# A change to a kernel

A Trainium2 kernel in Tile. Each change is traced through the code before it is run; then its result is given, and at the end why.

## The inputs

From the reference program:

~~~python
D_MODEL = 1024
BATCH = 1
SEQ = 2048
DEPTH = 2
N_MIXERS = 2
N_LAYERS_A = (DEPTH + 1) // 2
N_LAYERS_B = DEPTH // 2
MIX_WIDTH = D_MODEL
CONV_WIDTH = 3
CONV_GROUPS = 8
POOL_WINDOWS = (2, 4, 8, 16)
N_POOL_GROUPS = len(POOL_WINDOWS)
POOL_GROUP_DIM = MIX_WIDTH // N_POOL_GROUPS
PLE_DIM = 256
EPS = 1e-6
kernel_name = "hybrid_shortconv_pool_ple_trunk"
_drawn_inputs = setup_inputs
def setup_inputs(seed: int = 0) -> dict:
    key = jax.random.key(seed)
    ks = jax.random.split(key, 16)
    f32 = jnp.float32
    E, D, G = MIX_WIDTH, D_MODEL, POOL_GROUP_DIM
    nrm = lambda k, shape, fan_in: jax.random.normal(k, shape, f32) * (fan_in ** -0.5)
    gain = lambda k, shape: 1.0 + 0.02 * jax.random.normal(k, shape, f32)
    return {
        "x": jax.random.normal(ks[0], (BATCH, SEQ, D), f32),
        "p": jax.random.normal(ks[1], (DEPTH, BATCH, SEQ, PLE_DIM), f32),
        "norm_mix": gain(ks[2], (DEPTH, D)),
        "a_w_in": nrm(ks[3], (N_LAYERS_A, D, 4 * E), D),
        "a_w_conv": nrm(ks[4], (N_LAYERS_A, CONV_WIDTH, E), CONV_WIDTH),
        "a_w_out": nrm(ks[5], (N_LAYERS_A, E, D), E),
        "b_w_in": nrm(ks[6], (N_LAYERS_B, D, 2 * E), D),
        "b_w_grp": nrm(ks[7], (N_LAYERS_B, N_POOL_GROUPS, G, G), G),
        "b_scale": gain(ks[8], (N_LAYERS_B, E)),
        "b_w_out": nrm(ks[9], (N_LAYERS_B, E, D), E),
        "ple_norm": gain(ks[10], (DEPTH, D)),
        "ple_w_gate": nrm(ks[11], (DEPTH, D, D), D),
        "ple_w_proj": nrm(ks[12], (DEPTH, PLE_DIM, D), PLE_DIM),
        "final_norm": gain(ks[13], (D,)),
    }
def setup_inputs(seed=0):
    import zlib
    import numpy as np
    out = dict(_drawn_inputs(seed))
    spreads = {}
    factors = {'b_scale': 25.352, 'ple_norm': 29.417, 'final_norm': 7.523}
    for name, (base, spread) in spreads.items():
        noise = np.random.default_rng([zlib.crc32(name.encode()), seed]).standard_normal(out[name].shape)
        drawn = base * np.exp(spread * noise) if base else spread * noise
        out[name] = __import__('jax').numpy.asarray(drawn.astype(out[name].dtype))
    for name, factor in factors.items():
        out[name] = (out[name] * factor).astype(out[name].dtype)
    return out
~~~

## The kernel

This version passes the check below.

~~~python
from contextlib import ExitStack
import concourse.bass as bass
import concourse.tile as tile
from concourse import mybir
from concourse._compat import with_exitstack
from concourse.bass_utils import run_bass_kernel_spmd as _run
from concourse.masks import make_identity
F32 = mybir.dt.float32
F32R = mybir.dt.float32
AF = mybir.ActivationFunctionType
ALU = mybir.AluOpType
P = 128
D = 1024
S = 2048
T = 512
KT = D // P
NCH = S // T
PLE = 256
EPS = 1e-6
WINDOWS = (2, 4, 8, 16)
HALO = 15
G_MIX, G_PLE, G_FIN, C_CONV, C_SCALE, C_INV = 0, 16, 32, 40, 64, 72
NPAR = C_INV + HALO
W_AIN = 0
W_AOUT = 32
W_GATE = (40, 50)
W_BZ = 60
W_BOUT = 68
W_UT = 76
W_GRP = 84
NGRAN = 86
LOOK = 3
@with_exitstack
def trunk_kernel(ctx: ExitStack, tc: tile.TileContext, xT, pT, wts, par, out):
    nc = tc.nc
    const = ctx.enter_context(tc.tile_pool(name="const", bufs=1))
    wring = ctx.enter_context(tc.tile_pool(name="wring", bufs=5))
    wproj = ctx.enter_context(tc.tile_pool(name="wproj", bufs=1))
    rawp = ctx.enter_context(tc.tile_pool(name="rawp", bufs=3))
    acts = ctx.enter_context(tc.tile_pool(name="acts", bufs=16))
    hp = ctx.enter_context(tc.tile_pool(name="hp", bufs=16))
    wk = ctx.enter_context(tc.tile_pool(name="wk", bufs=12))
    st = ctx.enter_context(tc.tile_pool(name="st", bufs=2))
    pm = ctx.enter_context(tc.tile_pool(name="pm", bufs=6, space=bass.MemoryType.PSUM))
    pst = ctx.enter_context(tc.tile_pool(name="pst", bufs=2, space=bass.MemoryType.PSUM))
    dram = ctx.enter_context(tc.tile_pool(name="dram", bufs=1, space=bass.MemoryType.DRAM))
    def wtile(dtype=F32):
        return wk.tile([P, 528], dtype, tag="wk", name="wk")
    par_sb = const.tile([P, NPAR], F32, name="par_sb")
    nc.sync.dma_start(out=par_sb, in_=par)
    def pcol(c):
        return par_sb[:, c:c + 1]
    ident4 = const.tile([P, 4, P], F32, name="ident4")
    for b in range(4):
        make_identity(nc, ident4[:, b, :])
    ones_f = const.tile([P, 1], F32, name="ones_f")
    nc.vector.memset(ones_f, 1.0)
    ones_s = const.tile([P, P], F32, name="ones_s")
    nc.vector.memset(ones_s, 1.0)
    ones_r = const.tile([P, P], F32R, name="ones_r")
    nc.vector.tensor_copy(out=ones_r, in_=ones_s)
    nhalf = const.tile([P, 4], F32, name="nhalf")
    nc.vector.memset(nhalf, -0.5)
    uh = const.tile([P, KT, 2], F32, name="uh")
    nc.vector.memset(uh, 0.0)
    qh = const.tile([P, KT, HALO], F32, name="qh")
    nc.vector.memset(qh, 0.0)
    wcomb = [dram.tile([P, KT, P], F32, name=f"wcomb{j}", tag=f"wcomb{j}") for j in range(KT)]
    def load_granule(key):
        raw = rawp.tile([P, D], F32, tag="raw", name="raw")
        kind, idx = key
        if kind == "comb":
            nc.sync.dma_start(out=raw, in_=wcomb[idx].rearrange("p k e -> p (k e)"))
        elif kind == "p":
            nc.sync.dma_start(out=raw, in_=pT[idx])
        else:
            nc.sync.dma_start(out=raw, in_=wts[idx])
        pool, tag = {"proj": (wproj, "wproj"), "proj2": (wproj, "wproj"), "p": (wproj, "pt")}.get(kind, (wring, "w"))
        w = pool.tile([P, 2, D], F32R, tag=tag, name="w")
        nc.scalar.copy(out=w[:, 0, :], in_=raw)
        nc.vector.tensor_tensor(out=w[:, 1, :], in0=raw, in1=w[:, 0, :].bitcast(F32), op=ALU.subtract)
        return w
    order = [("proj", W_GRP)]
    for g in range(4):
        if g == 2:
            order.append(("proj2", W_GRP + 1))
        order += [("w", W_UT + 2 * g), ("w", W_UT + 2 * g + 1)]
    def gate_order(layer, ch):
        base = W_GATE[layer]
        r = [("p", layer * NCH + ch)]
        for h in range(2):
            r += [("proj2" if h else "proj", base + 8 + h)] + [("w", base + 4 * h + o) for o in range(4)]
        return r
    for ch in range(NCH):
        order += [("w", W_AIN + i) for i in range(32)]
        order += [("w", W_AOUT + i) for i in range(8)]
        order += gate_order(0, ch)
        for j in range(KT):
            order += [("comb", j), ("w", W_BZ + j)]
        order += [("w", W_BOUT + i) for i in range(8)]
        order += gate_order(1, ch)
    loaded = []
    pos = [0]
    def next_granule(key):
        while len(loaded) < len(order) and len(loaded) <= pos[0] + LOOK:
            nk = order[len(loaded)]
            if nk[0] == "proj2" and len(loaded) > pos[0]:
                break
            loaded.append(load_granule(nk))
        assert order[pos[0]] == key, (order[pos[0]], key)
        w = loaded[pos[0]]
        pos[0] += 1
        return w
    def mm(ps, w, col, act, k, first, last):
        wh, wl = w[:, 0, col:col + P], w[:, 1, col:col + P]
        ah, al = act
        nc.tensor.matmul(out=ps, lhsT=wh, rhs=ah, start=first, stop=last)
    def psum():
        return pm.tile([P, T], F32, tag="mm", name="mm")
    def dense(key, a):
        w = next_granule(key)
        ps = psum()
        for k in range(KT):
            mm(ps, w, k * P, (a[k][:, 0, :], a[k][:, 1, :]), k, k == 0, k == KT - 1)
        return ps
    def new_act():
        return acts.tile([P, 2, T], F32R, tag="act", name="act")
    def split_act(y):
        a = new_act()
        nc.scalar.copy(out=a[:, 0, :], in_=y)
        nc.vector.tensor_tensor(out=a[:, 1, :], in0=y, in1=a[:, 0, :].bitcast(F32), op=ALU.subtract)
        return a
    def split_scaled(h, gcol):
        a = new_act()
        nc.scalar.activation(out=a[:, 0, :], in_=h, func=AF.Copy, scale=pcol(gcol))
        nc.vector.scalar_tensor_tensor(out=a[:, 1, :], in0=h, scalar=pcol(gcol), in1=a[:, 0, :].bitcast(F32),
                                       op0=ALU.mult, op1=ALU.subtract)
        return a
    class Stat:
        def __init__(self):
            self.acc = st.tile([P, T], F32, tag="acc", name="acc")
            self.n = 0
        def add(self, h):
            if self.n == 0:
                nc.scalar.activation(out=self.acc, in_=h, func=AF.Square)
            else:
                sq = wtile()
                nc.scalar.activation(out=sq[:, :T], in_=h, func=AF.Square)
                nc.vector.tensor_tensor(out=self.acc, in0=self.acc, in1=sq[:, :T], op=ALU.add)
            self.n += 1
        def finish(self):
            tot = pst.tile([P, T], F32, tag="st", name="tot")
            for b in range(4):
                nc.tensor.matmul(out=tot[:, b:b + 1], lhsT=self.acc[:, b * P:(b + 1) * P], rhs=ones_f,
                                 start=True, stop=True)
            ms = st.tile([P, 4], F32, tag="ms", name="ms")
            nc.vector.tensor_scalar(out=ms, in0=tot[:, 0:4], scalar1=1.0 / D, scalar2=EPS,
                                    op0=ALU.mult, op1=ALU.add)
            r = st.tile([P, 4], F32, tag="r", name="r")
            nc.gpsimd.tensor_tensor(out=r, in0=ms, in1=nhalf, op=ALU.pow)
            rh = st.tile([P, 4], F32R, tag="rh", name="rh")
            nc.vector.tensor_copy(out=rh, in_=r)
            rl = st.tile([P, 4], F32, tag="rl", name="rl")
            nc.vector.tensor_tensor(out=rl, in0=r, in1=rh.bitcast(F32), op=ALU.subtract)
            bc = pst.tile([P, T], F32, tag="st", name="bc")
            for i, src in enumerate((rh.bitcast(F32), rl)):
                dg = st.tile([P, 4, P], F32R, tag="dg", name="dg")
                nc.vector.tensor_tensor(out=dg, in0=ident4, in1=src.unsqueeze(2).to_broadcast([P, 4, P]), op=ALU.mult)
                nc.tensor.matmul(out=bc, lhsT=ones_r, rhs=dg.rearrange("p a b -> p (a b)"),
                                 start=i == 0, stop=i == 1)
            rb = st.tile([P, T], F32, tag="rb", name="rb")
            nc.scalar.copy(out=rb, in_=bc)
            return rb
    def load_x(ch):
        hs = []
        for k in range(KT):
            h = hp.tile([P, T], F32, tag="h", name="h")
            nc.sync.dma_start(out=h, in_=xT[ch, :, k, :])
            hs.append(h)
        return hs
    def norm_in(hs):
        s = Stat()
        for k in range(KT):
            s.add(hs[k])
        rb = s.finish()
        a = []
        for k in range(KT):
            hn = wtile()
            nc.vector.scalar_tensor_tensor(out=hn[:, :T], in0=hs[k], scalar=pcol(G_MIX + k), in1=rb,
                                           op0=ALU.mult, op1=ALU.mult)
            a.append(split_act(hn[:, :T]))
        return a
    def fold(g, wg):
        u = [next_granule(("w", W_UT + 2 * g + c)) for c in range(2)]
        for half in range(2):
            sb = [hp.tile([P, 4, P], F32, tag="h", name="wc") for _ in range(2)]
            for kk in range(4):
                k = half * 4 + kk
                ps = pm.tile([P, 2, P], F32, tag="mm", name="mm")
                for c in range(2):
                    col = ((g % 2) * 2 + c) * PLE
                    mm(ps.rearrange("p a b -> p (a b)"), u[c], k * P,
                       (wg[:, 0, col:col + PLE], wg[:, 1, col:col + PLE]), c, c == 0, c == 1)
                nc.scalar.copy(out=sb[0][:, kk, :], in_=ps[:, 0, :])
                nc.vector.tensor_copy(out=sb[1][:, kk, :], in_=ps[:, 1, :])
            for i in range(2):
                nc.sync.dma_start(out=wcomb[2 * g + i][:, half * 4:half * 4 + 4, :], in_=sb[i])
    def mixer_a(ch, a):
        ys = []
        for j in range(KT):
            c_ps = dense(("w", W_AIN + 4 * j), a)
            c_sb = wtile()
            nc.scalar.copy(out=c_sb[:, :T], in_=c_ps)
            v_ps = dense(("w", W_AIN + 4 * j + 1), a)
            u = wtile()
            nc.vector.tensor_copy(out=u[:, 0:2], in_=uh[:, j, :])
            nc.vector.tensor_tensor(out=u[:, 2:2 + T], in0=v_ps, in1=c_sb[:, :T], op=ALU.mult)
            if ch + 1 < NCH:
                nc.vector.tensor_copy(out=uh[:, j, :], in_=u[:, T:T + 2])
            cv = wtile()
            nc.scalar.activation(out=cv[:, :T], in_=u[:, 0:T], func=AF.Copy, scale=pcol(C_CONV + j))
            for t in (1, 2):
                nc.vector.scalar_tensor_tensor(out=cv[:, :T], in0=u[:, t:t + T], scalar=pcol(C_CONV + 8 * t + j),
                                               in1=cv[:, :T], op0=ALU.mult, op1=ALU.add)
            z_ps = dense(("w", W_AIN + 4 * j + 2), a)
            zs = wtile()
            nc.scalar.activation(out=zs[:, :T], in_=z_ps, func=AF.Sigmoid)
            nc.vector.tensor_tensor(out=zs[:, :T], in0=z_ps, in1=zs[:, :T], op=ALU.mult)
            b_ps = dense(("w", W_AIN + 4 * j + 3), a)
            y = wtile()
            nc.vector.tensor_tensor(out=y[:, :T], in0=b_ps, in1=cv[:, :T], op=ALU.mult)
            nc.vector.tensor_tensor(out=y[:, :T], in0=y[:, :T], in1=zs[:, :T], op=ALU.mult)
            ys.append(split_act(y[:, :T]))
        return ys
    def mixer_b(ch, a, rb):
        ys = []
        for j in range(KT):
            w = WINDOWS[j // 2]
            q_ps = dense(("comb", j), a)
            q = wtile()
            nc.vector.tensor_copy(out=q[:, 0:HALO], in_=qh[:, j, :])
            nc.vector.tensor_tensor(out=q[:, HALO:HALO + T], in0=q_ps, in1=rb, op=ALU.mult)
            if ch + 1 < NCH:
                nc.vector.tensor_copy(out=qh[:, j, :], in_=q[:, T:T + HALO])
            end = HALO + T
            cur, step = q, 1
            while step < w:
                lo = HALO - (w - 2 * step)
                nxt = wtile()
                nc.vector.tensor_tensor(out=nxt[:, lo:end], in0=cur[:, lo:end], in1=cur[:, lo - step:end - step],
                                        op=ALU.add)
                cur, step = nxt, 2 * step
            d = wtile()
            lo = 0
            if ch == 0:
                lo = w - 1
                nc.vector.tensor_tensor(out=d[:, 0:lo], in0=cur[:, HALO:HALO + lo], in1=par_sb[:, C_INV:C_INV + lo],
                                        op=ALU.mult)
                nc.vector.tensor_tensor(out=d[:, 0:lo], in0=d[:, 0:lo], in1=q[:, HALO:HALO + lo], op=ALU.subtract)
            nc.vector.scalar_tensor_tensor(out=d[:, lo:T], in0=cur[:, HALO + lo:end], scalar=1.0 / w,
                                           in1=q[:, HALO + lo:end], op0=ALU.mult, op1=ALU.subtract)
            z_ps = dense(("w", W_BZ + j), a)
            z = wtile()
            nc.vector.tensor_tensor(out=z[:, :T], in0=z_ps, in1=rb, op=ALU.mult)
            sg = wtile()
            nc.scalar.activation(out=sg[:, :T], in_=z[:, :T], func=AF.Sigmoid)
            nc.vector.tensor_tensor(out=z[:, :T], in0=z[:, :T], in1=sg[:, :T], op=ALU.mult)
            nc.vector.scalar_tensor_tensor(out=d[:, :T], in0=d[:, :T], scalar=pcol(C_SCALE + j), in1=z[:, :T],
                                           op0=ALU.mult, op1=ALU.mult)
            ys.append(split_act(d[:, :T]))
        return ys
    def mixer_out(base, ys, hs, layer):
        s = Stat()
        a = []
        for k in range(KT):
            ps = dense(("w", base + k), ys)
            nc.vector.tensor_tensor(out=hs[k], in0=ps, in1=hs[k], op=ALU.add)
            a.append(split_scaled(hs[k], G_PLE + 8 * layer + k))
            s.add(hs[k])
        return a, s.finish()
    def gate(layer, ch, a, hs, rb, next_gain):
        s = Stat()
        nxt = []
        pt = next_granule(("p", layer * NCH + ch))
        base = W_GATE[layer]
        for k in range(KT):
            if k % 4 == 0:
                wp = next_granule(("proj2" if k else "proj", base + 8 + k // 4))
            g_ps = dense(("w", base + k), a)
            p_ps = psum()
            for i in range(2):
                mm(p_ps, wp, ((k % 4) * 2 + i) * P, (pt[:, 0, i * T:(i + 1) * T], pt[:, 1, i * T:(i + 1) * T]),
                   i, i == 0, i == 1)
            t = wtile()
            nc.vector.tensor_tensor(out=t[:, :T], in0=g_ps, in1=rb, op=ALU.mult)
            nc.scalar.activation(out=t[:, :T], in_=t[:, :T], func=AF.Sigmoid)
            nc.vector.tensor_tensor(out=t[:, :T], in0=p_ps, in1=t[:, :T], op=ALU.mult)
            nc.vector.tensor_tensor(out=hs[k], in0=hs[k], in1=t[:, :T], op=ALU.add)
            if next_gain is not None:
                nxt.append(split_scaled(hs[k], next_gain + k))
            s.add(hs[k])
        return nxt, s
    hs = load_x(0)
    a = norm_in(hs)
    wg = next_granule(("proj", W_GRP))
    fold(0, wg)
    fold(1, wg)
    wg = next_granule(("proj2", W_GRP + 1))
    fold(2, wg)
    fold(3, wg)
    for ch in range(NCH):
        ys = mixer_a(ch, a)
        a, rb = mixer_out(W_AOUT, ys, hs, 0)
        a, s = gate(0, ch, a, hs, rb, G_MIX + 8)
        rb = s.finish()
        ys = mixer_b(ch, a, rb)
        a, rb = mixer_out(W_BOUT, ys, hs, 1)
        if ch + 1 < NCH:
            nhs = load_x(ch + 1)
            na = norm_in(nhs)
        _, s = gate(1, ch, a, hs, rb, None)
        rb = s.finish()
        for k in range(KT):
            nc.vector.scalar_tensor_tensor(out=hs[k], in0=hs[k], scalar=pcol(G_FIN + k), in1=rb,
                                           op0=ALU.mult, op1=ALU.mult)
            nc.sync.dma_start(out=out[ch, :, k, :], in_=hs[k])
        if ch + 1 < NCH:
            hs, a = nhs, na
def kernel(x, p, norm_mix, a_w_in, a_w_conv, a_w_out, b_w_in, b_w_grp, b_scale, b_w_out,
           ple_norm, ple_w_gate, ple_w_proj, final_norm):
    import numpy as np
    import concourse.bacc as bacc
    (x, p, norm_mix, a_w_in, a_w_conv, a_w_out, b_w_in, b_w_grp, b_scale, b_w_out,
     ple_norm, ple_w_gate, ple_w_proj, final_norm) = (
        np.asarray(t) for t in (x, p, norm_mix, a_w_in, a_w_conv, a_w_out, b_w_in, b_w_grp, b_scale, b_w_out,
                                ple_norm, ple_w_gate, ple_w_proj, final_norm))
    def chunks(t, nk):
        return t.reshape(NCH, T, nk, P).transpose(0, 3, 2, 1)
    def granules(w):
        n = w.shape[1] // P
        return w.reshape(KT, P, n, P).transpose(2, 1, 0, 3).reshape(n, P, D)
    xT = chunks(x[0], KT)
    pT = np.stack([chunks(p[i, 0], 2) for i in range(2)]).reshape(2 * NCH, P, 2 * T)
    ain = granules(a_w_in[0]).reshape(4, KT, P, D)
    parts = [ain[[1, 2, 3, 0]].transpose(1, 0, 2, 3).reshape(32, P, D), granules(a_w_out[0])]
    for i in range(2):
        proj = ple_w_proj[i].reshape(2, P, 2, 4, P).transpose(2, 1, 3, 0, 4).reshape(2, P, D)
        parts += [granules(ple_w_gate[i]), proj]
    parts += [granules(b_w_in[0][:, D:]), granules(b_w_out[0])]
    parts += [b_w_in[0][:, :D].T.reshape(KT, P, D),
              b_w_grp[0].reshape(2, 2, 2, P, 256).transpose(0, 3, 1, 2, 4).reshape(2, P, D)]
    wts = np.concatenate(parts, axis=0)
    def cols(v):
        return v.reshape(-1, P).T
    inv = np.broadcast_to((1.0 / np.arange(1, HALO + 1)).astype(np.float32), (P, HALO))
    par = np.concatenate([cols(norm_mix), cols(ple_norm), cols(final_norm), cols(a_w_conv[0]), cols(b_scale[0]), inv],
                         axis=1)
    nc = bacc.Bacc("TRN2", target_bir_lowering=False, num_devices=1, dynamic_dma_scratch_size=1024)
    arrays, aps = {}, []
    for name, arr in (("xT", xT), ("pT", pT), ("wts", wts), ("par", par)):
        arr = np.ascontiguousarray(arr)
        arrays[f"in_{name}_dram"] = arr
        aps.append(nc.dram_tensor(f"in_{name}_dram", arr.shape, F32, kind="ExternalInput").ap())
    aps.append(nc.dram_tensor("out_0_dram", (NCH, P, KT, T), F32, kind="ExternalOutput").ap())
    with tile.TileContext(nc) as tc:
        trunk_kernel(tc, *aps)
    r = _run(nc, [arrays], core_ids=[0])
    o = r.results[0]["out_0_dram"]
    return np.ascontiguousarray(o.transpose(0, 3, 2, 1)).reshape(1, S, D)
~~~

## The check

Each version is built for the chip and then run in the instruction-level simulator with its race detector on. The run must end, and the outputs must be finite and agree with the reference within bounds. A version can fail by a data race, a semaphore race, a deadlock, NaN or inf, wrong values, a read of memory that it has not written, or a refusal by the build. The simulator fills memory that was never written with NaN and refuses most reads of bytes that still belong to an earlier tile. Tile gives a tile its slot at its first write; tiles of one tag take their slots in the order in which the code first writes them, while other ready work may be reordered; a deadlock over slots is found when the kernel is built.

## Change 1, to the kernel above

~~~diff
--- before.py
+++ after.py
@@ -6,7 +6,7 @@
 from concourse.bass_utils import run_bass_kernel_spmd as _run
 from concourse.masks import make_identity
 F32 = mybir.dt.float32
-F32R = mybir.dt.float32
+F32R = mybir.dt.float32r
 AF = mybir.ActivationFunctionType
 ALU = mybir.AluOpType
 P = 128
@@ -30,6 +30,7 @@
 W_GRP = 84
 NGRAN = 86
 LOOK = 3
+LAG = 3
 @with_exitstack
 def trunk_kernel(ctx: ExitStack, tc: tile.TileContext, xT, pT, wts, par, out):
     nc = tc.nc
@@ -75,21 +76,27 @@
             nc.sync.dma_start(out=raw, in_=pT[idx])
         else:
             nc.sync.dma_start(out=raw, in_=wts[idx])
-        pool, tag = {"proj": (wproj, "wproj"), "proj2": (wproj, "wproj"), "p": (wproj, "pt")}.get(kind, (wring, "w"))
-        w = pool.tile([P, 2, D], F32R, tag=tag, name="w")
-        nc.scalar.copy(out=w[:, 0, :], in_=raw)
-        nc.vector.tensor_tensor(out=w[:, 1, :], in0=raw, in1=w[:, 0, :].bitcast(F32), op=ALU.subtract)
-        return w
+        if kind == "proj3":
+            hi, lo = (new_act().rearrange("p a t -> p (a t)") for _ in range(2))
+        else:
+            pool, tag = {"proj": (wproj, "wproj"), "proj2": (wproj, "wproj"), "p": (wproj, "pt")}.get(kind, (wring, "w"))
+            w = pool.tile([P, 2, D], F32R, tag=tag, name="w")
+            hi, lo = w[:, 0, :], w[:, 1, :]
+        nc.scalar.copy(out=hi, in_=raw)
+        nc.vector.tensor_tensor(out=lo, in0=raw, in1=hi.bitcast(F32), op=ALU.subtract)
+        return hi, lo
     order = [("proj", W_GRP)]
     for g in range(4):
         if g == 2:
             order.append(("proj2", W_GRP + 1))
         order += [("w", W_UT + 2 * g), ("w", W_UT + 2 * g + 1)]
+    def proj_kind(h, layer, ch):
+        return "proj" if h == 0 else "proj3" if (layer, ch) == (1, NCH - 1) else "proj2"
     def gate_order(layer, ch):
         base = W_GATE[layer]
         r = [("p", layer * NCH + ch)]
         for h in range(2):
-            r += [("proj2" if h else "proj", base + 8 + h)] + [("w", base + 4 * h + o) for o in range(4)]
+            r += [(proj_kind(h, layer, ch), base + 8 + h)] + [("w", base + 4 * h + o) for o in range(4)]
         return r
     for ch in range(NCH):
         order += [("w", W_AIN + i) for i in range(32)]
@@ -101,28 +108,37 @@
         order += gate_order(1, ch)
     loaded = []
     pos = [0]
-    def next_granule(key):
-        while len(loaded) < len(order) and len(loaded) <= pos[0] + LOOK:
+    look = [LOOK]
+    def prefetch(upto):
+        while len(loaded) < len(order) and len(loaded) <= upto:
             nk = order[len(loaded)]
             if nk[0] == "proj2" and len(loaded) > pos[0]:
                 break
             loaded.append(load_granule(nk))
+    def next_granule(key):
+        prefetch(pos[0] + look[0])
         assert order[pos[0]] == key, (order[pos[0]], key)
         w = loaded[pos[0]]
         pos[0] += 1
         return w
-    def mm(ps, w, col, act, k, first, last):
-        wh, wl = w[:, 0, col:col + P], w[:, 1, col:col + P]
+    def mm(ps, w, col, act, first, last):
+        wh, wl = w[0][:, col:col + P], w[1][:, col:col + P]
         ah, al = act
-        nc.tensor.matmul(out=ps, lhsT=wh, rhs=ah, start=first, stop=last)
-    def psum():
-        return pm.tile([P, T], F32, tag="mm", name="mm")
+        nc.tensor.matmul(out=ps, lhsT=wh, rhs=ah, start=first, stop=False)
+        nc.tensor.matmul(out=ps, lhsT=wh, rhs=al, start=False, stop=False)
+        nc.tensor.matmul(out=ps, lhsT=wl, rhs=ah, start=False, stop=last)
+    hooks = []
+    def psum(n=T):
+        return pm.tile([P, n], F32, tag="mm", name="mm")
+    def dense_w(w, a, c0=0, c1=T):
+        ps = psum(c1 - c0)
+        for k in range(KT):
+            mm(ps, w, k * P, (a[k][:, 0, c0:c1], a[k][:, 1, c0:c1]), k == 0, k == KT - 1)
+        if hooks:
+            hooks.pop(0)()
+        return ps
     def dense(key, a):
-        w = next_granule(key)
-        ps = psum()
-        for k in range(KT):
-            mm(ps, w, k * P, (a[k][:, 0, :], a[k][:, 1, :]), k, k == 0, k == KT - 1)
-        return ps
+        return dense_w(next_granule(key), a)
     def new_act():
         return acts.tile([P, 2, T], F32R, tag="act", name="act")
     def split_act(y):
@@ -137,40 +153,61 @@
                                        op0=ALU.mult, op1=ALU.subtract)
         return a
     class Stat:
-        def __init__(self):
+        def __init__(self, n=T):
+            self.cols = n
+            self.nb = n // P
             self.acc = st.tile([P, T], F32, tag="acc", name="acc")
             self.n = 0
-        def add(self, h):
+            self.rb = None
+        def add(self, h, eng=None):
+            acc = self.acc[:, :self.cols]
             if self.n == 0:
-                nc.scalar.activation(out=self.acc, in_=h, func=AF.Square)
+                nc.scalar.activation(out=acc, in_=h, func=AF.Square)
             else:
-                sq = wtile()
-                nc.scalar.activation(out=sq[:, :T], in_=h, func=AF.Square)
-                nc.vector.tensor_tensor(out=self.acc, in0=self.acc, in1=sq[:, :T], op=ALU.add)
+                sq = wtile()[:, :self.cols]
+                nc.scalar.activation(out=sq, in_=h, func=AF.Square)
+                (eng or nc.gpsimd).tensor_tensor(out=acc, in0=acc, in1=sq, op=ALU.add)
             self.n += 1
-        def finish(self):
+        def total(self):
+            nb = self.nb
             tot = pst.tile([P, T], F32, tag="st", name="tot")
-            for b in range(4):
+            for b in range(nb):
                 nc.tensor.matmul(out=tot[:, b:b + 1], lhsT=self.acc[:, b * P:(b + 1) * P], rhs=ones_f,
                                  start=True, stop=True)
             ms = st.tile([P, 4], F32, tag="ms", name="ms")
-            nc.vector.tensor_scalar(out=ms, in0=tot[:, 0:4], scalar1=1.0 / D, scalar2=EPS,
+            nc.vector.tensor_scalar(out=ms[:, :nb], in0=tot[:, 0:nb], scalar1=1.0 / D, scalar2=EPS,
                                     op0=ALU.mult, op1=ALU.add)
             r = st.tile([P, 4], F32, tag="r", name="r")
-            nc.gpsimd.tensor_tensor(out=r, in0=ms, in1=nhalf, op=ALU.pow)
+            nc.gpsimd.tensor_tensor(out=r[:, :nb], in0=ms[:, :nb], in1=nhalf[:, :nb], op=ALU.pow)
+            return r
+        def fin1(self):
+            r = self.total()
             rh = st.tile([P, 4], F32R, tag="rh", name="rh")
             nc.vector.tensor_copy(out=rh, in_=r)
             rl = st.tile([P, 4], F32, tag="rl", name="rl")
             nc.vector.tensor_tensor(out=rl, in0=r, in1=rh.bitcast(F32), op=ALU.subtract)
-            bc = pst.tile([P, T], F32, tag="st", name="bc")
-            for i, src in enumerate((rh.bitcast(F32), rl)):
+            self.dg = []
+            for src in (rh.bitcast(F32), rl):
                 dg = st.tile([P, 4, P], F32R, tag="dg", name="dg")
                 nc.vector.tensor_tensor(out=dg, in0=ident4, in1=src.unsqueeze(2).to_broadcast([P, 4, P]), op=ALU.mult)
+                self.dg.append(dg)
+        def fin2(self):
+            bc = pst.tile([P, T], F32, tag="st", name="bc")
+            for i, dg in enumerate(self.dg):
                 nc.tensor.matmul(out=bc, lhsT=ones_r, rhs=dg.rearrange("p a b -> p (a b)"),
                                  start=i == 0, stop=i == 1)
-            rb = st.tile([P, T], F32, tag="rb", name="rb")
-            nc.scalar.copy(out=rb, in_=bc)
-            return rb
+            self.rb = st.tile([P, T], F32, tag="rb", name="rb")
+            nc.scalar.copy(out=self.rb, in_=bc)
+        def fin_fast(self):
+            r = self.total()
+            nb = self.nb
+            dg = st.tile([P, 4, P], F32, tag="dg", name="dg")
+            nc.vector.tensor_tensor(out=dg[:, :nb, :], in0=ident4[:, :nb, :],
+                                    in1=r[:, :nb].unsqueeze(2).to_broadcast([P, nb, P]), op=ALU.mult)
+            bc = pst.tile([P, T], F32, tag="st", name="bc")
+            nc.tensor.matmul(out=bc[:, :self.cols], lhsT=ones_s, rhs=dg[:, :nb, :].rearrange("p a b -> p (a b)"),
+                             start=True, stop=True)
+            return bc[:, :self.cols]
     def load_x(ch):
         hs = []
         for k in range(KT):
@@ -178,33 +215,27 @@
             nc.sync.dma_start(out=h, in_=xT[ch, :, k, :])
             hs.append(h)
         return hs
-    def norm_in(hs):
-        s = Stat()
-        for k in range(KT):
-            s.add(hs[k])
-        rb = s.finish()
-        a = []
-        for k in range(KT):
-            hn = wtile()
-            nc.vector.scalar_tensor_tensor(out=hn[:, :T], in0=hs[k], scalar=pcol(G_MIX + k), in1=rb,
-                                           op0=ALU.mult, op1=ALU.mult)
-            a.append(split_act(hn[:, :T]))
-        return a
+    def norm_tile(h, k, rb, eng):
+        hn = wtile()[:, :T]
+        eng.tensor_tensor(out=hn, in0=h, in1=rb, op=ALU.mult)
+        return split_scaled(hn, G_MIX + k)
     def fold(g, wg):
         u = [next_granule(("w", W_UT + 2 * g + c)) for c in range(2)]
         for half in range(2):
-            sb = [hp.tile([P, 4, P], F32, tag="h", name="wc") for _ in range(2)]
+            sb = acts.tile([P, 2, 4, P], F32, tag="act", name="wc")
             for kk in range(4):
                 k = half * 4 + kk
                 ps = pm.tile([P, 2, P], F32, tag="mm", name="mm")
                 for c in range(2):
                     col = ((g % 2) * 2 + c) * PLE
                     mm(ps.rearrange("p a b -> p (a b)"), u[c], k * P,
-                       (wg[:, 0, col:col + PLE], wg[:, 1, col:col + PLE]), c, c == 0, c == 1)
-                nc.scalar.copy(out=sb[0][:, kk, :], in_=ps[:, 0, :])
-                nc.vector.tensor_copy(out=sb[1][:, kk, :], in_=ps[:, 1, :])
+                       (wg[0][:, col:col + PLE], wg[1][:, col:col + PLE]), c == 0, c == 1)
+                if kk % 2:
+                    nc.vector.tensor_copy(out=sb[:, :, kk, :], in_=ps)
+                else:
+                    nc.scalar.copy(out=sb[:, :, kk, :], in_=ps)
             for i in range(2):
-                nc.sync.dma_start(out=wcomb[2 * g + i][:, half * 4:half * 4 + 4, :], in_=sb[i])
+                nc.sync.dma_start(out=wcomb[2 * g + i][:, half * 4:half * 4 + 4, :], in_=sb[:, i, :, :])
     def mixer_a(ch, a):
         ys = []
         for j in range(KT):
@@ -213,10 +244,10 @@
             nc.scalar.copy(out=c_sb[:, :T], in_=c_ps)
             v_ps = dense(("w", W_AIN + 4 * j + 1), a)
             u = wtile()
-            nc.vector.tensor_copy(out=u[:, 0:2], in_=uh[:, j, :])
+            nc.gpsimd.tensor_copy(out=u[:, 0:2], in_=uh[:, j, :])
             nc.vector.tensor_tensor(out=u[:, 2:2 + T], in0=v_ps, in1=c_sb[:, :T], op=ALU.mult)
             if ch + 1 < NCH:
-                nc.vector.tensor_copy(out=uh[:, j, :], in_=u[:, T:T + 2])
+                nc.gpsimd.tensor_copy(out=uh[:, j, :], in_=u[:, T:T + 2])
             cv = wtile()
             nc.scalar.activation(out=cv[:, :T], in_=u[:, 0:T], func=AF.Copy, scale=pcol(C_CONV + j))
             for t in (1, 2):
@@ -232,16 +263,19 @@
             nc.vector.tensor_tensor(out=y[:, :T], in0=y[:, :T], in1=zs[:, :T], op=ALU.mult)
             ys.append(split_act(y[:, :T]))
         return ys
-    def mixer_b(ch, a, rb):
+    def mixer_b(ch, a, s, extra):
         ys = []
+        hooks.extend([s.fin1, s.fin2])
         for j in range(KT):
             w = WINDOWS[j // 2]
             q_ps = dense(("comb", j), a)
+            z_ps = dense(("w", W_BZ + j), a)
+            rb = s.rb
             q = wtile()
-            nc.vector.tensor_copy(out=q[:, 0:HALO], in_=qh[:, j, :])
+            nc.gpsimd.tensor_copy(out=q[:, 0:HALO], in_=qh[:, j, :])
             nc.vector.tensor_tensor(out=q[:, HALO:HALO + T], in0=q_ps, in1=rb, op=ALU.mult)
             if ch + 1 < NCH:
-                nc.vector.tensor_copy(out=qh[:, j, :], in_=q[:, T:T + HALO])
+                nc.gpsimd.tensor_copy(out=qh[:, j, :], in_=q[:, T:T + HALO])
             end = HALO + T
             cur, step = q, 1
             while step < w:
@@ -259,7 +293,6 @@
                 nc.vector.tensor_tensor(out=d[:, 0:lo], in0=d[:, 0:lo], in1=q[:, HALO:HALO + lo], op=ALU.subtract)
             nc.vector.scalar_tensor_tensor(out=d[:, lo:T], in0=cur[:, HALO + lo:end], scalar=1.0 / w,
                                            in1=q[:, HALO + lo:end], op0=ALU.mult, op1=ALU.subtract)
-            z_ps = dense(("w", W_BZ + j), a)
             z = wtile()
             nc.vector.tensor_tensor(out=z[:, :T], in0=z_ps, in1=rb, op=ALU.mult)
             sg = wtile()
@@ -268,6 +301,7 @@
             nc.vector.scalar_tensor_tensor(out=d[:, :T], in0=d[:, :T], scalar=pcol(C_SCALE + j), in1=z[:, :T],
                                            op0=ALU.mult, op1=ALU.mult)
             ys.append(split_act(d[:, :T]))
+            extra(j)
         return ys
     def mixer_out(base, ys, hs, layer):
         s = Stat()
@@ -277,55 +311,119 @@
             nc.vector.tensor_tensor(out=hs[k], in0=ps, in1=hs[k], op=ALU.add)
             a.append(split_scaled(hs[k], G_PLE + 8 * layer + k))
             s.add(hs[k])
-        return a, s.finish()
-    def gate(layer, ch, a, hs, rb, next_gain):
+        return a, s
+    def gate_mm(w, wp, pt, a, k, c0, c1):
+        g_ps = dense_w(w, a, c0, c1)
+        p_ps = psum(c1 - c0)
+        for i in range(2):
+            mm(p_ps, wp, ((k % 4) * 2 + i) * P, (pt[0][:, i * T + c0:i * T + c1], pt[1][:, i * T + c0:i * T + c1]),
+               i == 0, i == 1)
+        return g_ps, p_ps
+    def gate_out(g_ps, p_ps, h, rb, c0, c1):
+        t = wtile()[:, :c1 - c0]
+        nc.vector.tensor_tensor(out=t, in0=g_ps, in1=rb[:, c0:c1], op=ALU.mult)
+        nc.scalar.activation(out=t, in_=t, func=AF.Sigmoid)
+        nc.vector.tensor_tensor(out=t, in0=p_ps, in1=t, op=ALU.mult)
+        nc.vector.tensor_tensor(out=h[:, c0:c1], in0=h[:, c0:c1], in1=t, op=ALU.add)
+    def gate(layer, ch, a, hs, s_in, next_gain, extra):
+        hooks.extend([s_in.fin1, s_in.fin2])
         s = Stat()
         nxt = []
         pt = next_granule(("p", layer * NCH + ch))
         base = W_GATE[layer]
+        held = []
         for k in range(KT):
             if k % 4 == 0:
-                wp = next_granule(("proj2" if k else "proj", base + 8 + k // 4))
-            g_ps = dense(("w", base + k), a)
-            p_ps = psum()
-            for i in range(2):
-                mm(p_ps, wp, ((k % 4) * 2 + i) * P, (pt[:, 0, i * T:(i + 1) * T], pt[:, 1, i * T:(i + 1) * T]),
-                   i, i == 0, i == 1)
-            t = wtile()
-            nc.vector.tensor_tensor(out=t[:, :T], in0=g_ps, in1=rb, op=ALU.mult)
-            nc.scalar.activation(out=t[:, :T], in_=t[:, :T], func=AF.Sigmoid)
-            nc.vector.tensor_tensor(out=t[:, :T], in0=p_ps, in1=t[:, :T], op=ALU.mult)
-            nc.vector.tensor_tensor(out=hs[k], in0=hs[k], in1=t[:, :T], op=ALU.add)
-            if next_gain is not None:
-                nxt.append(split_scaled(hs[k], next_gain + k))
-            s.add(hs[k])
+                wp = next_granule((proj_kind(k // 4, layer, ch), base + 8 + k // 4))
+            held.append((k,) + gate_mm(next_granule(("w", base + k)), wp, pt, a, k, 0, T))
+            if s_in.rb is None:
+                continue
+            for kk, g_ps, p_ps in held:
+                gate_out(g_ps, p_ps, hs[kk], s_in.rb, 0, T)
+                if next_gain is not None:
+                    nxt.append(split_scaled(hs[kk], next_gain + kk))
+                s.add(hs[kk])
+                extra(kk)
+            held = []
         return nxt, s
+    def scale_out(ch, hs, rb, k, c0, c1):
+        nc.vector.scalar_tensor_tensor(out=hs[k][:, c0:c1], in0=hs[k][:, c0:c1], scalar=pcol(G_FIN + k), in1=rb,
+                                       op0=ALU.mult, op1=ALU.mult)
+        nc.sync.dma_start(out=out[ch, :, k, c0:c1], in_=hs[k][:, c0:c1])
+    def finals(ch, hs, s):
+        def last():
+            s.fin2()
+            for k in range(KT):
+                scale_out(ch, hs, s.rb, k, 0, T)
+        return [s.fin1, last]
+    def gate_last(layer, ch, a, hs, s_in):
+        hooks.extend([s_in.fin1, s_in.fin2])
+        pt = next_granule(("p", layer * NCH + ch))
+        base = W_GATE[layer]
+        half = T // 2
+        ss = [Stat(half), Stat(half)]
+        held, ws, wps = [], {}, {}
+        seq = []
+        for i in range(KT + LAG):
+            if i < KT:
+                seq.append((i, 0))
+            if i >= LAG:
+                seq.append((i - LAG, 1))
+        def finish(hf):
+            c0 = hf * half
+            rb = ss[hf].fin_fast()
+            for k in range(KT):
+                scale_out(ch, hs, rb, k, c0, c0 + half)
+        for k, hf in seq:
+            if hf == 0:
+                if k % 4 == 0:
+                    wps[k // 4] = next_granule((proj_kind(k // 4, layer, ch), base + 8 + k // 4))
+                ws[k] = next_granule(("w", base + k))
+            c0, c1 = hf * half, (hf + 1) * half
+            held.append((k, hf) + gate_mm(ws[k], wps[k // 4], pt, a, k, c0, c1))
+            if s_in.rb is None:
+                continue
+            for kk, h2, g_ps, p_ps in held:
+                b0, b1 = h2 * half, (h2 + 1) * half
+                gate_out(g_ps, p_ps, hs[kk], s_in.rb, b0, b1)
+                ss[h2].add(hs[kk][:, b0:b1], nc.vector)
+                if kk == KT - 1:
+                    finish(h2)
+            held = []
+    prefetch(2)
     hs = load_x(0)
-    a = norm_in(hs)
+    s0 = Stat()
+    for k in range(KT):
+        s0.add(hs[k], nc.vector)
+    s0.fin1()
+    s0.fin2()
     wg = next_granule(("proj", W_GRP))
     fold(0, wg)
     fold(1, wg)
     wg = next_granule(("proj2", W_GRP + 1))
     fold(2, wg)
     fold(3, wg)
+    a = [norm_tile(hs[k], k, s0.rb, nc.vector if k % 2 else nc.gpsimd) for k in range(KT)]
     for ch in range(NCH):
+        more = ch + 1 < NCH
         ys = mixer_a(ch, a)
-        a, rb = mixer_out(W_AOUT, ys, hs, 0)
-        a, s = gate(0, ch, a, hs, rb, G_MIX + 8)
-        rb = s.finish()
-        ys = mixer_b(ch, a, rb)
-        a, rb = mixer_out(W_BOUT, ys, hs, 1)
-        if ch + 1 < NCH:
+        a, s = mixer_out(W_AOUT, ys, hs, 0)
+        a, s = gate(0, ch, a, hs, s, G_MIX + 8, lambda k: None)
+        if more:
             nhs = load_x(ch + 1)
-            na = norm_in(nhs)
-        _, s = gate(1, ch, a, hs, rb, None)
-        rb = s.finish()
-        for k in range(KT):
-            nc.vector.scalar_tensor_tensor(out=hs[k], in0=hs[k], scalar=pcol(G_FIN + k), in1=rb,
-                                           op0=ALU.mult, op1=ALU.mult)
-            nc.sync.dma_start(out=out[ch, :, k, :], in_=hs[k])
-        if ch + 1 < NCH:
-            hs, a = nhs, na
+            ns = Stat()
+        ys = mixer_b(ch, a, s, (lambda j: ns.add(nhs[j])) if more else (lambda j: None))
+        if more:
+            hooks.extend([lambda: None, ns.fin1, ns.fin2])
+        a, s = mixer_out(W_BOUT, ys, hs, 1)
+        if not more:
+            look[0] = 1
+            gate_last(1, ch, a, hs, s)
+            break
+        na = []
+        _, s = gate(1, ch, a, hs, s, None, lambda k: na.append(norm_tile(nhs[k], k, ns.rb, nc.gpsimd)))
+        hooks.extend(finals(ch, hs, s))
+        hs, a = nhs, na
 def kernel(x, p, norm_mix, a_w_in, a_w_conv, a_w_out, b_w_in, b_w_grp, b_scale, b_w_out,
            ple_norm, ple_w_gate, ple_w_proj, final_norm):
     import numpy as np
~~~

### Trace

1. Hunks, in order.
- `F32R` becomes `float32r`; `LAG = 3` is added.
- `load_granule` returns a pair `(hi, lo)`. A new kind `proj3` takes two tiles of tag "act" instead of one of "wproj".
- `proj_kind` picks `proj3` for layer 1, chunk 3, half 1.
- `prefetch`, `look` and `hooks` are new. `mm` issues three matmuls. `psum(n)` and `dense_w` take column ranges.
- `Stat` splits into `total`, `fin1`, `fin2` and `fin_fast`; the accumulate moves to GpSimd by default.
- `norm_in` becomes `norm_tile`. `fold` stages in tag "act" instead of "h".
- Halo copies move to GpSimd. `mixer_b` issues z before reading `s.rb`.
- `gate` holds PSUM pairs until rb exists. `gate_last` works in halves of 256 columns. Final scaling is deferred through hooks.
- The driver is rewritten around these.

2. float32r operands. Does every matmul see matching types, written as float32r? `hi` comes from `nc.scalar.copy` into a float32r tile, and `lo` from `tensor_tensor` into one. In the `proj3` branch both are `new_act()` tiles [P,2,512], rearranged to 1024 columns, which equals D. Activations are float32r in both halves. `ones_r` and the two `dg` tiles of `fin1` are float32r. `fin_fast` uses `ones_s` with an F32 `dg`, both plain fp32, and `total` uses F32 `acc` and `ones_f`. No matmul mixes the two types.

3. Accumulation flags. For k=0 the three matmuls carry start True, False, False. For k=7 only the third has `stop=last`. For middle k all starts are False. The PSUM page of the Trainium skill says a first_mm clears the bits of the whole bank in the written quadrants, so a second open group there would be harmed. Each `ps` is its own tile, padded to a bank, and a group's matmuls have no other start between them. In `total`, four start=True matmuls write separate columns and none accumulates afterwards. The terms are wh·ah + wh·al + wl·ah, so what is lost is the tiny lo·lo term. Values hold.

4. Hooks: is `s.rb` ever None when used? `mixer_b` extends [fin1, fin2]; `dense(comb 0)` pops fin1, `dense(W_BZ)` pops fin2, and `rb = s.rb` follows. `mixer_out` for B with more chunks pops the empty lambda, ns.fin1 and ns.fin2 at k=0,1,2, so `ns.rb` exists before `gate(1)`. All `ns.add` calls ran in mixer_b j=0..7, before ns.fin1. In `gate`, k=0 pops fin1 and k=1 pops fin2, and then both held entries flush. `finals` is popped by the first two denses of the next `mixer_a`. No leftover remains when the next extension comes.

5. PSUM slots. "mm" has 6. In `gate`, held reaches two pairs, 4 tiles, and then flushes; `gate_last` at (0,0),(1,0) also reaches 4. fin1/fin2 use "st" (2 slots): tot, then bc, each read before its slot is needed again. In `finish(0)` bc is read by eight `scale_out` calls; `finish(1)` takes the tot slot and then the bc slot, after those reads in code order. 6+2 fills the eight banks as before.

6. Weight ring, 5 slots. In `gate_last`, `ws[k]` lives until (k,1). On entry the LOOK=3 window has loaded p, proj and w0. With look=1: at w2, w3 is loaded; at w3, proj3. Live: w0..w3. Then (0,1) frees w0. proj3's turn loads w4; w4's turn loads w5, so live are w1..w5, five. (1,1) frees w1 before w5's turn loads w6: w2..w6, five. At w6: w3..w7, five. It fits exactly. In `fold`, u0, u1 and three ahead also make five.

7. Why proj3? `wps[0]` is used at (3,1), after the second projection is loaded. A single-slot "wproj" would be a cycle; proj3 goes to "act". Are there act slots? At its load, the ys of mixer_out are all read, `a` holds 8, and two more make 10 of 16. Is it loaded too early? The last mixer_out granule reaches only w0, so the load falls in `gate_last`. `proj_kind` gives the same key in `gate_order` and at use, so the assert holds. Ordinary `proj2` is still held back until its position, when all k<4 matmuls are already issued.

8. Other act use. gate(1): `a` 8 + `na` 8 = 16; next mixer_a: `na` 8 + ys 8, the old `a` being done. fold's eight tiles drain by DMA before `a` is made; [P,2,4,P] is the same 4096 bytes.

9. Tag "h", 16 slots. `load_x(ch+1)` comes before mixer_b; hs of ch-1 was scaled and stored by `last` inside mixer_a(ch), earlier in code and on the sync queue. hs(ch) 8 + nhs 8 = 16. No cycle.

10. Pool "st", 2 slots per tag. acc: gate0.s, ns, then mixer_out.s; the third needs gate0.s, read by fin1 at the start of mixer_b. In mixer_out k=0, ns and s are live, two. In gate(1), s follows ns's fin1. In `gate_last`, ss[0] and ss[1] follow the fin1 read of s_in.acc. rb: ns.rb and mixer_out.rb are both live in gate(1); the finals' rb comes after both are done. dg: each fin1 makes two and its fin2 comes before any other fin1.

11. Are unwritten bytes read? Half Stats write `acc[:, :256]`, and total reads b=0,1 only. `ms`, `r` and `dg` are all cut to `:nb` = 2. `fin1` reads the whole of `r`, but only for full Stats, nb=4. `bc[:, :256]` has the shape of the output slice. The halo tiles `uh` and `qh` are memset and then saved from a written `u[:, T:T+2]` or `q[:, T:T+15]`.

12. Engine legality. GpSimd now runs accumulates, halo copies and norm multiplies: `acc`, `sq`, `uh`, `u`, `qh`, `q`, `h` and `rb` are all SBUF, as the PSUM page of the Trainium skill demands. Vector operations take at most one PSUM tensor: `g_ps` with SBUF rb, `p_ps` with t, `bc` with hs. Cross-engine order is derived by Tile from tile accesses; none of these accesses bypasses it.

13. `gate_last` halves: (7,0) triggers `finish(0)`, which overwrites columns 0..255 of hs while (4,1)..(7,1) touch 256..511. Every half-0 square has been taken first. `pt` slices i*T+c0..i*T+c1 are 256 wide and match `p_ps`. The output is covered in both halves.

14. Space: tags and sizes are unchanged, so no growth. wk keeps 12 slots and at most about eight are live (q, four sums, d, z, sg).

15. Weighing: nothing fails. The riskiest access is the weight ring at exactly five in `gate_last`, closed by `look[0] = 1` with LAG=3; next is the proj3 pair, closed by the freed ys slots. What remains is a builder rule on float32r that is not printed. The forecast is a pass.

Verdict before the run: it passes the check (chance of passing: 87 in 100).

### Result

The version passed the check.

## Why change 1 passed

A near version deadlocked:

~~~text
DeadlockException: Deadlock detected!
Tile w_13550 (needed by I-13551, InstTensorCopy from kernel.py::80) is waiting for a slot of tag 'wproj' of pool 'wproj' (bufs=1); all of that tag's slots are held by w_13241.
Tile w_13565 (needed by I-13566, InstTensorCopy from kernel.py::80) is waiting for a slot of tag 'w' (without tag= or offset=, a tile's tag is its name) of pool 'wring' (bufs=5); all of that tag's slots are held by w_13315, w_13322, w_13327, w_13555, w_13560.
If the tiles on a line above must be live at the same time, raise bufs= for their tag or give some of them another tag.
  line 455, in kernel: with tile.TileContext(nc) as tc:
~~~

From that version to this one (the hunks that bear on the fault; 6 others are left out):

~~~diff
--- before.py
+++ after.py
@@ -76,9 +77,13 @@
         else:
             nc.sync.dma_start(out=raw, in_=wts[idx])
-        pool, tag = {"proj": (wproj, "wproj"), "proj2": (wproj, "wproj"), "p": (wproj, "pt")}.get(kind, (wring, "w"))
-        w = pool.tile([P, 2, D], F32R, tag=tag, name="w")
-        nc.scalar.copy(out=w[:, 0, :], in_=raw)
-        nc.vector.tensor_tensor(out=w[:, 1, :], in0=raw, in1=w[:, 0, :].bitcast(F32), op=ALU.subtract)
-        return w
+        if kind == "proj3":
+            hi, lo = (new_act().rearrange("p a t -> p (a t)") for _ in range(2))
+        else:
+            pool, tag = {"proj": (wproj, "wproj"), "proj2": (wproj, "wproj"), "p": (wproj, "pt")}.get(kind, (wring, "w"))
+            w = pool.tile([P, 2, D], F32R, tag=tag, name="w")
+            hi, lo = w[:, 0, :], w[:, 1, :]
+        nc.scalar.copy(out=hi, in_=raw)
+        nc.vector.tensor_tensor(out=lo, in0=raw, in1=hi.bitcast(F32), op=ALU.subtract)
+        return hi, lo
     order = [("proj", W_GRP)]
     for g in range(4):
@@ -86,9 +91,11 @@
             order.append(("proj2", W_GRP + 1))
         order += [("w", W_UT + 2 * g), ("w", W_UT + 2 * g + 1)]
+    def proj_kind(h, layer, ch):
+        return "proj" if h == 0 else "proj3" if (layer, ch) == (1, NCH - 1) else "proj2"
     def gate_order(layer, ch):
         base = W_GATE[layer]
         r = [("p", layer * NCH + ch)]
         for h in range(2):
-            r += [("proj2" if h else "proj", base + 8 + h)] + [("w", base + 4 * h + o) for o in range(4)]
+            r += [(proj_kind(h, layer, ch), base + 8 + h)] + [("w", base + 4 * h + o) for o in range(4)]
         return r
     for ch in range(NCH):
@@ -102,4 +109,5 @@
     loaded = []
     pos = [0]
+    look = [LOOK]
     def prefetch(upto):
         while len(loaded) < len(order) and len(loaded) <= upto:
@@ -109,5 +117,5 @@
             loaded.append(load_granule(nk))
     def next_granule(key):
-        prefetch(pos[0] + LOOK)
+        prefetch(pos[0] + look[0])
         assert order[pos[0]] == key, (order[pos[0]], key)
         w = loaded[pos[0]]
@@ -371,5 +378,5 @@
             if hf == 0:
                 if k % 4 == 0:
-                    wps[k // 4] = next_granule(("proj2" if k else "proj", base + 8 + k // 4))
+                    wps[k // 4] = next_granule((proj_kind(k // 4, layer, ch), base + 8 + k // 4))
                 ws[k] = next_granule(("w", base + k))
             c0, c1 = hf * half, (hf + 1) * half
@@ -411,4 +418,5 @@
         a, s = mixer_out(W_BOUT, ys, hs, 1)
         if not more:
+            look[0] = 1
             gate_last(1, ch, a, hs, s)
             break
~~~

The tightest place is `gate_last`. `(1, 1)` to `(3, 1)` still read `wps[0]` after `(4, 0)` needs the second projection, and "wproj" has one slot. `proj_kind` returns "proj3" there, and `load_granule` puts hi and lo into two "act" tiles, where 8 of 16 are live.

The near version shows what this prevents. In it, key "proj2" asked for "wproj": `w_13550` waits on `w_13241`, likely projection 0. The p_ps matmul of `(4, 0)` needs it. `(1, 1)` to `(3, 1)`, which would free the slot, write "mm" tiles later, and tiles of one tag are first written in code order. That closes the cycle (settled Tile rule plus message).

The message's ring line fits `LOOK` = 3 at projection 1: w1, w2, w3 (`w_13315`, `w_13322`, `w_13327`), w4 and w5 (`w_13555`, `w_13560`) fill five slots, and w6 (`w_13565`) waits. These pairings are likely, read from id order. `look[0] = 1` postpones w6 to w5's turn, after `(1, 1)` has freed w1, so the peak is five. Whether the ring wait alone would deadlock: not run.

The trace in hindsight. The forecast was right. Steps 6 and 7 decided it: the ring peaks at exactly five (w1..w5, w2..w6, w3..w7), and step 7 names the "wproj" cycle that the near version met.

Step 3 says "In `total`, four start=True matmuls"; the loop is `range(nb)`, so a half Stat issues two. Step 6 says of `fold` that "three ahead also make five"; for g=0 "proj2" stops the prefetch at four granules, for g=1 two are live, and five holds only for g=2 and 3. Neither changes the outcome.

The pass settles step 15's doubt about a float32r builder rule for this build; it settles nothing about the chip.

To carry over. When a loop is skewed so that a later phase rereads an operand, extend each tile's life to that last reader and recount every ring and single-slot tag, prefetch depth included, at the step where the next operand of that tag is loaded.
